# Reworking the near-diagonal score path of the gated recurrence: score levels paired two to a PSUM bank, a second attention layer, and copies on the Pool engine

A Trainium2 kernel in raw Bass, reviewed for correctness before it was run.

## The reference

~~~python
import jax, jax.numpy as jnp
from jax import lax
import numpy as np
D_MODEL = 1024
BATCH = 1
SEQ = 1024
DEPTH = 1
D_MIX = D_MODEL
D_CONV = D_MIX // 2
CONV_GROUPS = 8
CONV_WIDTH = 31
D_HGRN = D_MIX - D_CONV
HGRN_HEADS = 4
HGRN_HEAD_DIM = D_HGRN // HGRN_HEADS
HGRN_CHUNK = 64
D_IN = 2 * D_CONV + 4 * D_HGRN
PEER_HEADS = 8
PEER_KEY_DIM = 256
PEER_N_KEYS = 128
PEER_N_EXPERTS = PEER_N_KEYS * PEER_N_KEYS
PEER_TOPK = 16
PEER_BLOCK = 128
EPS = 1e-6
kernel_name = "hybrid_conv_hgrn2_peer_block"
def rmsnorm(x, g):
    xf = x.astype(jnp.float32)
    xf = xf * lax.rsqrt(jnp.mean(xf * xf, axis=-1, keepdims=True) + EPS)
    return (xf * g.astype(jnp.float32)).astype(x.dtype)
def conformer_conv(a, gate, conv_w, conv_b, norm_g, norm_b):
    bsz, s, _ = a.shape
    h = a * jax.nn.sigmoid(gate)
    h = lax.conv_general_dilated(
        h, conv_w[:, None, :].astype(h.dtype), window_strides=(1,),
        padding=[(CONV_WIDTH - 1, 0)],
        dimension_numbers=('NWC', 'WIO', 'NWC'),
        feature_group_count=D_CONV) + conv_b.astype(h.dtype)
    hf = h.astype(jnp.float32).reshape(bsz, s, CONV_GROUPS, D_CONV // CONV_GROUPS)
    mu = jnp.mean(hf, axis=-1, keepdims=True)
    var = jnp.mean(jnp.square(hf - mu), axis=-1, keepdims=True)
    hf = ((hf - mu) * lax.rsqrt(var + EPS)).reshape(bsz, s, D_CONV)
    hf = hf * norm_g.astype(jnp.float32) + norm_b.astype(jnp.float32)
    return jax.nn.silu(hf).astype(a.dtype)
def _hgrn2_chunk(state, inp):
    q, k, v, log_f = inp
    b = jnp.cumsum(log_f, axis=2)
    inter = jnp.einsum('bhtk,bhkv->bhtv', q * jnp.exp(b), state)
    tri = jnp.tril(jnp.ones((HGRN_CHUNK, HGRN_CHUNK), dtype=bool))
    diff = b[:, :, :, None, :] - b[:, :, None, :, :]
    decay = jnp.exp(jnp.where(tri[:, :, None], diff, -jnp.inf))
    scores = jnp.einsum('bhtk,bhsk,bhtsk->bhts', q, k, decay)
    intra = jnp.einsum('bhts,bhsv->bhtv', scores, v)
    b_last = b[:, :, -1, :]
    state = (jnp.exp(b_last)[..., None] * state
             + jnp.einsum('bhsk,bhsv->bhkv', k * jnp.exp(b_last[:, :, None, :] - b), v))
    return state, inter + intra
def hgrn2(q_in, f_in, i_in, g_in, lb, norm_g):
    bsz, s, _ = q_in.shape
    shp = (bsz, s, HGRN_HEADS, HGRN_HEAD_DIM)
    lbh = lb.reshape(HGRN_HEADS, HGRN_HEAD_DIM)
    z = f_in.astype(jnp.float32).reshape(shp)
    f = lbh + (1.0 - lbh) * jax.nn.sigmoid(z)
    log_f = jnp.log(f)
    k = (1.0 - lbh) * jax.nn.sigmoid(-z)
    q = jax.nn.silu(q_in.astype(jnp.float32)).reshape(shp)
    v = i_in.astype(jnp.float32).reshape(shp)
    nc = s // HGRN_CHUNK
    def to_chunks(t):
        return t.reshape(bsz, nc, HGRN_CHUNK, HGRN_HEADS, HGRN_HEAD_DIM).transpose(1, 0, 3, 2, 4)
    state0 = jnp.zeros((bsz, HGRN_HEADS, HGRN_HEAD_DIM, HGRN_HEAD_DIM), jnp.float32)
    _, o = lax.scan(_hgrn2_chunk, state0,
                    (to_chunks(q), to_chunks(k), to_chunks(v), to_chunks(log_f)))
    o = o.transpose(1, 0, 3, 2, 4).reshape(shp)
    o = o * lax.rsqrt(jnp.mean(o * o, axis=-1, keepdims=True) + EPS)
    o = o.reshape(bsz, s, D_HGRN) * norm_g.astype(jnp.float32)
    o = o * jax.nn.silu(g_in.astype(jnp.float32))
    return o.astype(q_in.dtype)
def peer(xn, w_query, sub_keys, u_tab, v_tab):
    bsz, s, d = xn.shape
    xt = xn.reshape(-1, d)
    t = xt.shape[0]
    q = (xt @ w_query).reshape(t, PEER_HEADS, 2, PEER_KEY_DIM // 2)
    sc = jnp.einsum('thpd,hpnd->thpn', q, sub_keys).astype(jnp.float32)
    s1, i1 = lax.top_k(sc[:, :, 0], PEER_TOPK)
    s2, i2 = lax.top_k(sc[:, :, 1], PEER_TOPK)
    cand = (s1[..., :, None] + s2[..., None, :]).reshape(t, PEER_HEADS, PEER_TOPK * PEER_TOPK)
    top_s, ci = lax.top_k(cand, PEER_TOPK)
    experts = (jnp.take_along_axis(i1, ci // PEER_TOPK, axis=-1) * PEER_N_KEYS
               + jnp.take_along_axis(i2, ci % PEER_TOPK, axis=-1))
    gate = jax.nn.softmax(top_s, axis=-1).astype(xn.dtype)
    nb = t // PEER_BLOCK
    def block(args):
        xb, eb, gb = args
        u = u_tab[eb]
        act = jax.nn.gelu(jnp.einsum('thkd,td->thk', u, xb), approximate=False)
        return jnp.einsum('thk,thkd->td', gb * act, v_tab[eb])
    y = lax.map(block, (xt.reshape(nb, PEER_BLOCK, d),
                        experts.reshape(nb, PEER_BLOCK, PEER_HEADS, PEER_TOPK),
                        gate.reshape(nb, PEER_BLOCK, PEER_HEADS, PEER_TOPK)))
    return y.reshape(bsz, s, d)
def setup_inputs(seed: int = 0) -> dict:
    key = jax.random.key(seed)
    ks = jax.random.split(key, 16)
    f32 = jnp.float32
    nrm = lambda k, shp, sc: jax.random.normal(k, shp, f32) * sc
    return {
        "x": jax.random.normal(ks[0], (BATCH, SEQ, D_MODEL), f32),
        "norm_mix_g": 1.0 + nrm(ks[1], (DEPTH, D_MODEL), 0.02),
        "w_in": nrm(ks[2], (DEPTH, D_MODEL, D_IN), D_MODEL ** -0.5),
        "conv_w": nrm(ks[3], (DEPTH, CONV_WIDTH, D_CONV), CONV_WIDTH ** -0.5),
        "conv_b": nrm(ks[4], (DEPTH, D_CONV), 0.02),
        "conv_norm_g": 1.0 + nrm(ks[5], (DEPTH, D_CONV), 0.02),
        "conv_norm_b": nrm(ks[6], (DEPTH, D_CONV), 0.02),
        "hgrn_lb_logits": nrm(ks[7], (DEPTH + 1, D_HGRN), 0.1),
        "hgrn_norm_g": 1.0 + nrm(ks[8], (DEPTH, D_HGRN), 0.02),
        "w_out": nrm(ks[9], (DEPTH, D_MIX, D_MODEL), D_MIX ** -0.5),
        "norm_ffn_g": 1.0 + nrm(ks[10], (DEPTH, D_MODEL), 0.02),
        "peer_w_query": nrm(ks[11], (DEPTH, D_MODEL, PEER_HEADS * PEER_KEY_DIM), D_MODEL ** -0.5),
        "peer_sub_keys": nrm(ks[12], (DEPTH, PEER_HEADS, 2, PEER_N_KEYS, PEER_KEY_DIM // 2),
                             (PEER_KEY_DIM // 2) ** -0.5),
        "peer_u": nrm(ks[13], (DEPTH, PEER_N_EXPERTS, D_MODEL), D_MODEL ** -0.5),
        "peer_v": nrm(ks[14], (DEPTH, PEER_N_EXPERTS, D_MODEL), 0.5),
        "final_norm_g": 1.0 + nrm(ks[15], (D_MODEL,), 0.02),
    }
def reference(x, norm_mix_g, w_in, conv_w, conv_b, conv_norm_g, conv_norm_b, hgrn_lb_logits,
              hgrn_norm_g, w_out, norm_ffn_g, peer_w_query, peer_sub_keys, peer_u, peer_v,
              final_norm_g):
    lb_all = jnp.cumsum(jax.nn.softmax(hgrn_lb_logits.astype(jnp.float32), axis=0), axis=0)
    splits = [D_CONV, 2 * D_CONV, 2 * D_CONV + D_HGRN, 2 * D_CONV + 2 * D_HGRN,
              2 * D_CONV + 3 * D_HGRN]
    h = x
    for l in range(DEPTH):
        xn = rmsnorm(h, norm_mix_g[l])
        proj = xn @ w_in[l]
        a, a_gate, qh, fh, ih, gh = jnp.split(proj, splits, axis=-1)
        y_conv = conformer_conv(a, a_gate, conv_w[l], conv_b[l], conv_norm_g[l], conv_norm_b[l])
        y_hgrn = hgrn2(qh, fh, ih, gh, lb_all[l], hgrn_norm_g[l])
        h = h + jnp.concatenate([y_conv, y_hgrn], axis=-1) @ w_out[l]
        h = h + peer(rmsnorm(h, norm_ffn_g[l]), peer_w_query[l], peer_sub_keys[l],
                     peer_u[l], peer_v[l])
    return rmsnorm(h, final_norm_g)
_drawn_inputs = setup_inputs
def setup_inputs(seed=0):
    import zlib
    import numpy as np
    out = dict(_drawn_inputs(seed))
    spreads = {}
    factors = {}
    for name, (base, spread) in spreads.items():
        noise = np.random.default_rng([zlib.crc32(name.encode()), seed]).standard_normal(out[name].shape)
        drawn = base * np.exp(spread * noise) if base else spread * noise
        out[name] = __import__('jax').numpy.asarray(drawn.astype(out[name].dtype))
    for name, factor in factors.items():
        out[name] = (out[name] * factor).astype(out[name].dtype)
    return out
~~~

## The kernel before

This version passed the check below.

Parts that the change does not touch are left out, as marked.

~~~python
from contextlib import ExitStack
import concourse.bass as bass
from concourse import mybir
from concourse.bass import IndirectOffsetOnAxis, ds
P = 128
T = 1024
D = 1024
TB = T // P
KC = D // P
HALF = 512
NH = T // HALF
CG = 4
TAPS = 31
PAD = TAPS - 1
GROUP = 64
CHUNK = 64
LEVELS = 6
HEADS = 8
HP = 2 * HEADS
NK = 128
TOPK = 16
SEL = HEADS * TOPK
GATHERED = 2
DENSE = TB - GATHERED
TD = DENSE * P
DHALF = TD // 2
GT = 32
CPG = 4
GROUPS = NK // CPG
PIECES = CPG
NSTAT = 16
EPS = 1e-6
BASE = 1
FOUR = 4
NEG = -3.0e38
XS = 16.0
WS = 256.0
BACK = 1.0 / (XS * WS)
ALU = mybir.AluOpType
ACT = mybir.ActivationFunctionType
# ... lines 41 to 45 left out
AX = mybir.AxisListType
PAR = {}
# ... lines 48 to 52 left out
NPAR = _at
EARLY_BANK = 4
# ... lines 55 to 57 left out
class Ring:
# ... lines 59 to 65 left out
    def high(self, act, s, turn):
        act.wait_ge(self.w_in[s], 16 * turn + 16)
        act.activation(self.wh[:, s, :], self.wf[:, s, :], ACT.Copy, scale=WS)
        act.activation(self.wf[:, s, :], self.wf[:, s, :], ACT.Copy, scale=WS).then_inc(self.w_hi, 1)
    def high_part(self, act, s, turn):
        act.wait_ge(self.w_in[s], 16 * turn + 16)
        act.activation(self.wh[:, s, :], self.wf[:, s, :], ACT.Copy, scale=WS).then_inc(self.w_hi, 1)
    def low_part(self, dve, s, item):
        dve.wait_ge(self.w_hi, item + (self.base + 1))
# ... lines 75 to 92 left out
EARLY_X = 2
# ... lines 94 to 96 left out
class NormSplit:
# ... lines 98 to 107 left out
    def out(self, t, u):
        return slice(4 * u, 4 * u + 4), slice(t * P, (t + 1) * P)
    def bank(self, t, u):
        return self.psum[:, self.banks[(2 * t + u) % 4], :]
    def square(self, act, t):
# ... lines 113 to 119 left out
    def high(self, act, t):
        for u in range(2):
            k, cols = self.out(t, u)
            act.wait_ge(self.tp_done, 2 * (self.first + t) + u + 1)
            act.activation(self.xh[:, k, cols], self.bank(t, u).rearrange("p (k n) -> p k n", k=4),
                           ACT.Copy).then_inc(self.hi_ok, 1)
    def mean(self, dve, t):
        dve.wait_ge(self.sq_done, self.first + t + 1)
# ... lines 128 to 153 left out
def hybrid_block(nc, x, const_f, const_b, const_m, const_e, params, mix_g, ffn_g, w_stream, w_v, w_out, w_q,
                 keys, u_t, u_rows, v_t, final_g, out, gates, acts, normed):
    top = ExitStack()
    with top:
        def sb(ctx, name, shape, dt):
            return ctx.enter_context(nc.sbuf_tensor(name, shape, dt))
        def sems(name):
            return top.enter_context(nc.semaphore(name))
        psum = top.enter_context(nc.psum_tensor("psum", [P, 8, HALF], F32))
# ... lines 163 to 217 left out
class Head:
# ... lines 219 to 242 left out
    def high_weight(self, act, c):
        act.wait_ge(self.w_ok, c + 1)
        act.activation(self.w_first[0][:, c, :], self.at[:, 0, c, :], ACT.Copy).then_inc(self.w_hi, 1)
    def low_weight(self, pool, c):
        pool.wait_ge(self.w_hi, c + 1)
# ... lines 248 to 264 left out
def mixer(nc, ctx, sb, sems, norms, psum, x, x_in, gain_in, spare, small, region_x, y, region_k, region_w, ident, group_mean, stat, const_b, const_m,
# ... lines 266 to 297 left out
    pad_ok = sems("pad_ok")
    lb_step = sems("lb_step")
    lb_exp = sems("lb_exp")
    ln_ok = sems("ln_ok")
    key_ok = sems("key_ok")
    conv = sems("conv")
    GATES, AS, F, Q, G = (0, 2), (1, 3), (4, 6), (6, 8), (8, 10)
    STREAM = (0, 2, 1, 3)
    BEFORE_V, V_ITEMS = F[0], KC // 2
    V_FIRST = 2 * BEFORE_V
    V_TURNS = TB // 4
    AS1_FIRST = 2 * AS[1] + 1
    def item(turn, s, before_v):
        return 2 * turn + s + (0 if before_v else V_ITEMS)
    in_glu = glu[:, :, :].rearrange("p c n -> p (c n)")[:, 0:8 * CG * P].rearrange(
        "p (i h t) -> p i h t", i=8, h=CG)
    hg_rest = hg_flat[:, :].rearrange("p (i h t) -> p i h t", i=6, h=CG)
    lev = [in_glu[:, i] for i in range(LEVELS)]
    k_end, q_beg = in_glu[:, LEVELS], in_glu[:, LEVELS + 1]
    near_k, near_q = (hg_rest[:, i] for i in range(2))
    att, k_end_t = (hg_rest[:, 2 + i] for i in range(2))
    state = [hg_rest[:, 4 + i] for i in range(2)]
    decay = sb(ctx, "hg_decay", [P, CG, 2], F32)
    LV = LEVELS + 1
    TINY, HUGE = 1e-34, 1e34
    SCORE = (0, 1, 6)
    NS = len(SCORE)
    G_BANK = 7
    G_FIRST, G_SECOND = 3, 5
    g_mm, g_out = sems("gate_mm"), sems("gate_out")
    def gate_half(n):
        c, h = divmod(n, NH)
        return G[0] + c // 2, c % 2, c, slice(h * HALF, (h + 1) * HALF)
    def unit(buf, n):
        c, h = divmod(n, NH)
        return buf[:, c, h * HALF:(h + 1) * HALF]
    C_BANK = SCORE[1]
    c_mm, c_ok = sems("center_mm"), sems("center_ok")
    init = sems("hg_init")
    x_sub, x_exp, q_mul = sems("x_sub"), sems("x_exp"), sems("q_mul")
    sc_mm, sc_ok = sems("sc_mm"), sems("sc_ok")
    kt_mm, kt_ok = sems("kt_mm"), sems("kt_ok")
    u_mm, s_ok, o_mm, o_ok = sems("u_mm"), sems("s_ok"), sems("o_mm"), sems("o_ok")
    BY_BLOCKS = 3
    CENTER_AT = 2
    TILE = 32
    LC = LV + 1
    near_att = sb(ctx, "hg_near", [P, CG, TILE], F32)
    near_m = sb(ctx, "hg_near_m", [P, LEVELS + 1, TILE], I32)
    LAST_QUERY = (1, 1)
    LAST_BANK = 3
    GATE_ITEMS = {0: (1, 0), 2: (0, 1), 4: (1, 1)}
    def bank(i):
        return psum[:, i, :].rearrange("p (h t) -> p h t", h=CG)
    def blocks(l):
        hs = CHUNK >> l
        for first in range(0, P, 2 * hs if l < BY_BLOCKS else TILE):
            if l < BY_BLOCKS:
                t = slice(first + hs, first + 2 * hs)
                yield slice(first, first + hs), t, t if l < 2 else slice(hs, 2 * hs)
            else:
                tile = slice(first, first + TILE)
                yield tile, tile, slice(0, TILE)
    def seg(ap, n):
        return ap.rearrange("p h (s i) -> p h s i", i=n)
    with nc.Block() as blk:
        @blk.sync
        def _(sp):
            def load(turn, s):
                ring.load(sp, s, w_stream[ds(turn * 2 + s, 1), :, :])
            ring.first_load(sp, w_stream)
            for i in range(EARLY_X, TB // 2):
                load_pair(sp, y, x, x_in, i)
            sp.dma_start(cm[:, :], const_m).then_inc(masks_in, 16)
            for turn in range(1, BEFORE_V):
                for s in range(2):
                    sp.wait_ge(w_lo, BASE + item(turn, s, True) - 1)
                    ring.load(sp, s, w_stream[2 * STREAM[turn] + s:2 * STREAM[turn] + s + 1, :, :])
            def load_v(j, seen):
# ... lines 377 to 418 left out
        def _(pe):
# ... lines 420 to 453 left out
            AHEAD = 3
# ... lines 455 to 472 left out
            for t in range(TB):
                a, cols = psum[:, t % 4, :], slice(t * P, (t + 1) * P)
                pe.wait_ge(proj_out[t % 4], BASE + F[1] + t // 4)
                for k in range(KC):
# ... lines 477 to 480 left out
            turns(F[1], G[0], False, V_TURNS)
            begin(pe, [sc_mm, kt_mm, u_mm, o_mm])
            pe.wait_ge(init, BASE + 1)
            pe.wait_ge(conv, BASE + CG * TAPS)
            for b in range(LAST_BANK):
                pe.wait_ge(proj_out[b], BASE + G[0] + V_TURNS)
            def gate_part(n, first, end):
# ... lines 488 to 490 left out
                    if n:
                        pe.wait_ge(g_out, n)
                for k in range(first, end):
                    row = slice(k * P, (k + 1) * P)
                    pe.matmul(psum[:, G_BANK, :], wh[:, s, row], xh[:, k, cols], start=(k == 0), stop=False)
                    pe.matmul(psum[:, G_BANK, :], wh[:, s, row], xl[:, k, cols], start=False, stop=False)
                    last = pe.matmul(psum[:, G_BANK, :], wl[:, s, row], xh[:, k, cols], start=False,
                                     stop=(k == KC - 1))
                if end == KC:
                    last.then_inc(g_mm, 1)
            for n in range(TB):
                v_blk = val[:, n, :].rearrange("p (h t) -> p h t", h=CG)
                for l in range(LV):
                    keys, queries = (lev[l], lev[l]) if l < LEVELS else (near_k, near_q)
                    pe.wait_ge(q_mul, BASE + n * (LV + 2) + (l + 1))
                    pe.wait_ge(sc_ok, BASE + n * LC + max(l + 1 - NS, 0))
                    if n and SCORE[l % NS] == C_BANK:
                        pe.wait_ge(c_ok, n)
                    for hh in range(CG):
                        for s, t, to in blocks(l):
                            last = pe.matmul(bank(SCORE[l % NS])[s, hh, to], keys[:, hh, s], queries[:, hh, t],
                                             start=True, stop=True)
                    last.then_inc(sc_mm, 1)
                pe.wait_ge(q_mul, BASE + n * (LV + 2) + (LV + 1))
                pe.wait_ge(kt_ok, BASE + n)
                for hh in range(CG):
                    last = pe.transpose(bank(2)[:, hh, :], k_end[:, hh, :], ident)
                last.then_inc(kt_mm, 1)
                gate_part(n, 0, G_FIRST)
                pe.wait_ge(kt_ok, BASE + n + 1)
                if n == 1:
                    pe.wait_ge(proj_out[LAST_BANK], BASE + G[0] + V_TURNS)
                if n >= 2:
                    pe.wait_ge(s_ok, BASE + n - 1)
                for hh in range(CG):
                    last = pe.matmul(bank(4 - n % 2)[:, hh, :], k_end_t[:, hh, :], v_blk[:, hh, :],
                                     start=True, stop=True)
                last.then_inc(u_mm, 1)
                pe.wait_ge(sc_ok, BASE + n * LC + LV)
                pe.matmul(psum[:, C_BANK, :], group_mean, unit(y, n), start=True, stop=True).then_inc(c_mm, 1)
                gate_part(n, G_FIRST, G_SECOND)
                pe.wait_ge(sc_ok, BASE + n * LC + LC)
                pe.wait_ge(o_ok, BASE + n)
                for hh in range(CG):
                    pe.matmul(bank(5)[:, hh, :], v_blk[:, hh, :], att[:, hh, :], start=(hh == 0), stop=False,
                              skip_group_check=True)
                pe.wait_ge(q_mul, BASE + n * (LV + 2) + (LV + 2))
                pe.wait_ge(s_ok, BASE + n)
                for hh in range(CG):
                    last = pe.matmul(bank(5)[:, hh, :], state[n % 2][:, hh, :], q_beg[:, hh, :], start=False,
                                     stop=True, skip_group_check=True)
                last.then_inc(o_mm, 1)
                gate_part(n, G_SECOND, KC)
        @blk.scalar
        def _(act):
            begin(act, [ring.w_hi, *proj_out, lb_exp, ln_ok])
            def high(turn, s, before_v):
                ring.high(act, s, turn + (0 if before_v else V_ITEMS // 2))
            def slices(turn, first, body, ahead, before_v, skip=0):
                for s in range(2):
                    for h in range(NH):
# ... lines 552 to 563 left out
            def silu_to(buf):
                return lambda ps, c, h: act.activation(buf[:, ds(c, 1), h * HALF:(h + 1) * HALF], ps, ACT.Silu,
                                                       scale=BACK)
            act.wait_ge(lb_step, BASE + 3)
            act.activation(tmp[2], tmp[1], ACT.Exp)
            act.activation(tmp[3], tmp[4], ACT.Exp).then_inc(lb_exp, 1)
            act.wait_ge(lb_step, BASE + 7)
            act.activation(tmp[2], lb, ACT.Sqrt)
            for i in range(TB + 2):
# ... lines 573 to 583 left out
            def high_v(j):
                act.wait_ge(w_in[j % 2], 16 * (BEFORE_V + j // 2) + 16)
                act.activation(wvh[:, 2 * j:2 * j + 2, :], wf[:, j % 2, :].rearrange("p (a n) -> p a n", a=2),
                               ACT.Copy, scale=WS)
                act.activation(wf[:, j % 2, :], wf[:, j % 2, :], ACT.Copy, scale=WS).then_inc(w_hi, 1)
            for s in range(2):
                for h in range(NH):
# ... lines 591 to 606 left out
            for t in range(TB):
                act.wait_ge(proj[t % 4], BASE + F[1] + t // 4 + 1)
                act.activation(val[:, t, :], psum[:, t % 4, :], ACT.Copy, scale=BACK).then_inc(proj_out[t % 4], 1)
                act.wait_ge(wo_in[t % 2], 16 * (t // 2) + 16)
                if t >= 2:
                    act.wait_ge(wo_out[t % 2], 32 * (t // 2))
                act.activation(wo_h[:, t % 2, :], wo_raw[:, t % 2, :], ACT.Copy, scale=WS)
                act.activation(wo_raw[:, t % 2, :], wo_raw[:, t % 2, :], ACT.Copy, scale=WS).then_inc(wo_hi, 1)
            act.wait_ge(lb_step, BASE + 7)
            for b in range(4):
                act.wait_ge(proj_out[b], BASE + F[1])
# ... lines 618 to 622 left out
            def outputs(n):
                act.wait_ge(o_mm, BASE + n + 1)
                act.activation(y[:, 4:8, ds(n * P, P)], bank(5), ACT.Copy)
                act.activation(logf[:, :, ds(n * P, P)], bank(5), ACT.Square).then_inc(o_ok, 1)
            def centered(n):
                act.wait_ge(c_mm, n + 1)
                act.activation(unit(y, n), psum[:, C_BANK, :], ACT.Copy)
                act.activation(key[:, :, ds(n * P, P)], bank(C_BANK), ACT.Square).then_inc(c_ok, 1)
            def gates(n):
                _, _, c, cols = gate_half(n)
                act.wait_ge(g_mm, n + 1)
                act.activation(gte[:, c, cols], psum[:, G_BANK, :], ACT.Copy, scale=BACK).then_inc(g_out, 1)
            def levels(n):
                b_blk = logf[:, :, ds(n * P, P)]
# ... lines 637 to 642 left out
                for l in range(LEVELS):
                    hs = CHUNK >> l
                    act.wait_ge(x_sub, BASE + n * LV + (l + 1))
                    a = seg(lev[l], 2 * hs)
                    act.activation(a[:, :, :, 0:hs], a[:, :, :, 0:hs], ACT.Exp, scale=-1.0)
                    act.activation(a[:, :, :, hs:2 * hs], a[:, :, :, hs:2 * hs], ACT.Exp).then_inc(x_exp, 1)
                    if n and l == CENTER_AT:
                        centered(n - 1)
                act.wait_ge(x_sub, BASE + n * LV + LV)
                act.activation(near_k, near_q, ACT.Exp, scale=-1.0)
                act.activation(near_q, near_q, ACT.Exp).then_inc(x_exp, 1)
# ... lines 654 to 665 left out
            def decays(n, first):
                b_blk = logf[:, :, ds(n * P, P)]
                if first:
                    last_queries()
                else:
                    levels(n)
                if not first:
                    outputs(n - 1)
                    gates(n - 1)
                act.wait_ge(o_mm, BASE + n)
                act.activation(q_beg, b_blk, ACT.Exp).then_inc(x_exp, 1)
                act.wait_ge(s_ok, BASE + n)
                act.activation(decay[:, :, 0:1], b_blk[:, :, P - 1:P], ACT.Exp).then_inc(x_exp, 1)
                for l in range(BY_BLOCKS):
                    act.wait_ge(sc_mm, BASE + n * LV + (l + 1))
                    for s, t, to in blocks(l):
                        out = att if l < 2 else near_att
                        last = act.activation(out[s, :, to], bank(SCORE[l % NS])[s, :, to], ACT.Copy)
                    last.then_inc(sc_ok, 1)
                if n == 0:
                    last_query(*LAST_QUERY)
                if n in GATE_ITEMS:
                    slot, turn = GATE_ITEMS[n]
                    ring.high_part(act, slot, first_g + turn)
                act.wait_ge(kt_mm, BASE + n + 1)
                act.wait_ge(u_mm, BASE + n)
                act.activation(k_end_t, bank(2), ACT.Copy).then_inc(kt_ok, 1)
                act.wait_ge(sc_ok, BASE + n * LC + LV)
                for first in range(0, P, TILE):
                    tile = slice(first, first + TILE)
                    last = act.activation(att[tile, :, tile], near_att[tile, :, :], ACT.Copy)
                last.then_inc(sc_ok, 1)
            first_g = (V_ITEMS + 2 * G[0]) // 2
            for n in range(TB):
                decays(n, n == 0)
            centered(TB - 1)
            outputs(TB - 1)
            gates(TB - 1)
        @blk.gpsimd
        def _(pool):
            begin(pool, [ring.w_lo, pad_ok, key_ok])
            def low(turn, s, before_v):
                ring.low(pool, s, item(turn, s, before_v))
            pool.memset(glu[:, :, 0:PAD], 0.0).then_inc(pad_ok, 1)
            pool.dma_start(restart[:, :], const_b[:, P * 8:P * 8 + T]).then_inc(restart_in, 16)
            for s in range(2):
# ... lines 712 to 719 left out
            with pool.Fori(1, AS[1]) as turn:
                for s in range(2):
                    low(turn, s, True)
            ring.low(pool, 0, AS1_FIRST - 1)
            low_v(0, AS1_FIRST)
# ... lines 725 to 733 left out
            for j in range(KC):
                pool.wait_ge(wo_hi, j + 1)
                pool.tensor_tensor(wo_l[:, j % 2, :], wo_raw[:, j % 2, :], wo_h[:, j % 2, :],
                                   ALU.subtract).then_inc(wo_lo, 1)
            pool.wait_ge(lb_step, BASE + 7)
            for b in range(4):
                pool.wait_ge(proj_out[b], BASE + F[1])
            for c in range(CG):
                pool.tensor_scalar(key[:, c, :], key[:, c, :], omlb[:, c:c + 1], 1.0,
                                   ALU.mult, ALU.mult).then_inc(key_ok, 1)
            with pool.Fori(F[1] + 1, G[0]) as turn:
                for s in range(2):
                    low(turn, s, False)
            for i in range(2):
                pool.wait_ge(wo_out[i], 32 * (KC // 2))
            pool.memset(att, 0.0)
            pool.memset(near_att[:, :, :], 0.0)
            pool.memset(state[0], 0.0).then_inc(init, 1)
            ring.low(pool, 0, item(G[0], 0, False))
            pool.tensor_scalar(hgrn_gain, param("hgrn_g"), XS, None, ALU.mult)
        @blk.vector
        def _(dve):
            begin(dve, [lb_step, conv])
            dve.tensor_tensor(group_mean, ident, group_mean, ALU.subtract)
            l0, l1 = param("lb0"), param("lb1")
            dve.tensor_tensor(tmp[0], l0, l1, ALU.max).then_inc(lb_step, 1)
            dve.wait_ge(lb_step, BASE + 1)
            dve.tensor_tensor(tmp[1], l0, tmp[0], ALU.subtract).then_inc(lb_step, 1)
            dve.tensor_tensor(tmp[4], l1, tmp[0], ALU.subtract).then_inc(lb_step, 1)
            dve.wait_ge(lb_exp, BASE + 1)
            dve.tensor_tensor(tmp[5], tmp[2], tmp[3], ALU.add).then_inc(lb_step, 1)
            dve.wait_ge(lb_step, BASE + 4)
            dve.reciprocal(tmp[0], tmp[5]).then_inc(lb_step, 1)
            dve.wait_ge(lb_step, BASE + 5)
            dve.tensor_tensor(lb, tmp[2], tmp[0], ALU.mult).then_inc(lb_step, 1)
            dve.tensor_tensor(omlb, tmp[3], tmp[0], ALU.mult).then_inc(lb_step, 1)
            for i in range(TB + 2):
                if i < TB:
# ... lines 772 to 778 left out
            dve.wait_ge(masks_in, 16)
            near, same = (cm[:, (LEVELS - 1 + i) * P:(LEVELS + i) * P] for i in range(2))
            dve.tensor_tensor(near, near, same, ALU.bitwise_or).then_inc(lb_step, 1)
            dve.wait_ge(lb_step, BASE + 8)
            masks = cm[:, :].rearrange("p (l t) -> p l t", t=P)
            for first in range(0, P, TILE):
                tile = slice(first, first + TILE)
                last = dve.tensor_copy(near_m[tile, :, :], masks[tile, :, tile])
            last.then_inc(lb_step, 1)
            def gated(pair, s):
                turn = AS[pair]
# ... lines 790 to 836 left out
            for c in range(CG):
                dve.wait_ge(ln_ok, BASE + c + 1)
                dve.tensor_tensor_scan(logf[:, c, :], restart[:, :], logf[:, c, :], 0.0, ALU.mult,
                                       ALU.add).then_inc(conv, 1)
            begin(dve, [init, x_sub, q_mul, sc_ok, s_ok])
            def exponents(n):
                b_blk = logf[:, :, ds(n * P, P)]
                if n:
                    dve.wait_ge(sc_mm, BASE + n * LV)
                for l in range(LV):
                    hs = CHUNK >> l
                    bs = seg(b_blk, 2 * hs)
                    ref = bs[:, :, :, hs - 1:hs].to_broadcast([P, CG, P // (2 * hs), 2 * hs])
                    to = lev[l] if l < LEVELS else near_q
                    dve.tensor_tensor(seg(to, 2 * hs), bs, ref, ALU.subtract).then_inc(x_sub, 1)
            def intra(n):
                q_blk = qry[:, :, ds(n * P, P)]
                k_blk = key[:, :, ds(n * P, P)]
                for l in range(LEVELS):
                    hs = CHUNK >> l
                    dve.wait_ge(x_exp, BASE + n * (LV + 3) + (l + 2))
                    a = seg(lev[l], 2 * hs)[:, :, :, 0:hs]
                    dve.tensor_tensor(a, a, seg(k_blk, 2 * hs)[:, :, :, 0:hs], ALU.mult)
                    a = seg(lev[l], 2 * hs)[:, :, :, hs:2 * hs]
                    dve.tensor_tensor(a, a, seg(q_blk, 2 * hs)[:, :, :, hs:2 * hs], ALU.mult).then_inc(q_mul, 1)
                dve.wait_ge(x_exp, BASE + n * (LV + 3) + (LV + 1))
                dve.scalar_tensor_tensor(out=near_k, in0=near_k, scalar=HUGE, in1=k_blk, op0=ALU.min, op1=ALU.mult)
                dve.scalar_tensor_tensor(out=near_q, in0=near_q, scalar=TINY, in1=q_blk, op0=ALU.max,
                                         op1=ALU.mult).then_inc(q_mul, 1)
                dve.tensor_tensor(k_end, k_end, k_blk, ALU.mult).then_inc(q_mul, 1)
                if n - 1 in GATE_ITEMS:
                    slot, turn = GATE_ITEMS[n - 1]
                    ring.low_part(dve, slot, item(G[0] + turn, slot, False))
                for l in range(BY_BLOCKS, LV):
                    dve.wait_ge(sc_mm, BASE + n * LV + (l + 1))
                    dve.wait_ge(sc_ok, BASE + n * LC + l)
                    dve.memset(decay[:, 0:1, 1:2], 0.0)
                    mask = near_m[:, l - 1:l, :].to_broadcast([P, CG, TILE])
                    dve.copy_predicated(near_att[:, :, :], mask, bank(SCORE[l % NS])[:, :, 0:TILE]).then_inc(sc_ok, 1)
                dve.wait_ge(x_exp, BASE + n * (LV + 3) + (LV + 2))
                dve.tensor_tensor(q_beg, q_beg, q_blk, ALU.mult).then_inc(q_mul, 1)
            def states(n):
                dve.wait_ge(u_mm, BASE + n + 1)
                dve.wait_ge(s_ok, BASE + n)
                dve.wait_ge(x_exp, BASE + n * (LV + 3) + (LV + 3))
                dve.wait_ge(o_mm, BASE + n)
                for hh in range(CG):
                    last = dve.scalar_tensor_tensor(out=state[(n + 1) % 2][:, hh, :], in0=state[n % 2][:, hh, :],
                                                    scalar=decay[:, hh, 0:1], in1=bank(4 - n % 2)[:, hh, :],
                                                    op0=ALU.mult, op1=ALU.add)
                last.then_inc(s_ok, 1)
            dve.wait_ge(conv, BASE + CG * TAPS + CG)
            for i in range(2):
                dve.wait_ge(wo_out[i], 32 * (KC // 2))
            exponents(0)
            dve.wait_ge(init, BASE + 1)
            dve.wait_ge(lb_step, BASE + 9)
            dve.wait_ge(key_ok, BASE + CG)
            for b in range(LAST_BANK):
# ... lines 896 to 906 left out
def project_out(nc, ctx, sb, sems, norms, psum, region_x, y, region_k, region_w, shared, param, spread_w, stash, ident, stat,
# ... lines 908 to 916 left out
    QUARTERS = HALF // P
    QUARTER = P // QUARTERS
    TILES = [slice(QUARTER * q, QUARTER * (q + 1)) for q in range(QUARTERS)]
    ROWS = [slice(QUARTER * q, QUARTER * q + NSTAT) for q in range(QUARTERS)]
# ... lines 921 to 927 left out
    ORDER = [*range(CG, 2 * CG), *range(CG)]
    UNITS = [(c, h) for h in range(NH) for c in ORDER]
    PER_HALF = len(ORDER)
# ... lines 931 to 944 left out
    with nc.Block() as blk:
# ... lines 946 to 960 left out
        def _(pe):
# ... lines 962 to 998 left out
            for t in range(TB):
# ... lines 1000 to 1023 left out
                if t == 2:
                    pe.wait_ge(scaled_ok, len(UNITS))
                if t >= 2:
                    n.transpose(pe, t - 2)
# ... lines 1028 to 1136 left out
def queries(nc, ctx, sb, sems, psum, xh, xl, ring, q_mm, w_q, next_ring, u_t, keys, scores):
# ... lines 1138 to 1146 left out
    PAIRS = HP // 2
# ... lines 1148 to 1151 left out
    with nc.Block() as blk:
        @blk.sync
        def _(sp):
            sp.dma_start(kt[:, :, :], keys).then_inc(k_in, 16)
            with sp.Fori(1, PAIRS) as pair:
                for s in range(2):
# ... lines 1158 to 1199 left out
        def _(act):
            begin(act, [q_hi], FOUR)
            def body(pair, next_high):
                for s in range(2):
                    for h in range(NH):
# ... lines 1205 to 1209 left out
                        if isinstance(pair, int) and pair == 0 and b == 0:
                            act.wait_ge(k_in, 16)
                            act.activation(kh[:, :, :], kt[:, :, :], ACT.Copy, scale=WS).then_inc(k_hi, 1)
                    next_high(act, s, pair + 1)
            body(0, ring.high)
# ... lines 1215 to 1254 left out
def select_and_activate(nc, ctx, sb, sems, psum, scores, ident, iota16, const_b, xh, xl, ring, u_t, gates, acts, rows,
                        row_gate, dot, normed, u_rows, head):
    PICK = 8
    PICKED = PICK * TB
    OCT = 8
    LANES = 2
    QUAD = OCT // 2
    ROWS = OCT // LANES
    SPREAD = TD // OCT // 2
    LEAD = 4
    ALONE = NK - PICKED - LEAD - SPREAD
    LOOP = 4
    FIRST_G = PICKED + LEAD
    LAST_G = FIRST_G + SPREAD
# ... lines 1269 to 1284 left out
    SLOT_ROWS = SEL // (NK - PICKED)
    RING = LOOP
    FEW, MANY = 2, 4
    FEW_TURNS, ALL_TURNS = 3, TB
    AHEAD = FEW * (FEW_TURNS - 1) + MANY * (ALL_TURNS - FEW_TURNS)
    FIRST_TILE = SEL // SLOT_ROWS
    SWITCH = (FIRST_TILE - AHEAD - LEAD) // LOOP
# ... lines 1292 to 1303 left out
    WIDE, NARROW = 4, 4
    CANDS = WIDE * TOPK + (TOPK - WIDE) * NARROW
# ... lines 1306 to 1328 left out
    STEPS = 26
    CAND_DONE = 17
    EXP_IN = 19
# ... lines 1332 to 1372 left out
    with nc.Block() as blk:
        @blk.sync
        def _(sp):
# ... lines 1376 to 1383 left out
            def spread(s, par, n, j):
                first = isinstance(n, int) and n == 0 and j == 0
                pick(s, par, n, j, loaded=j % 2 == 0 and not first)
                if j % 2 == 1:
# ... lines 1388 to 1390 left out
                    sp.dma_start(gates[ds(2 * n + u, 1), :, :].rearrange("a p n -> (a p) n"),
                                 tile[:, u, :, :].rearrange("p c t -> p (c t)")).then_inc(g_st[u], 16)
            def alone(s, par, j):
                if j >= ALONE - 2:
# ... lines 1395 to 1454 left out
        def _(act):
# ... lines 1456 to 1461 left out
            def pick(s, par, n, j, slot=None):
                if n is not None and j == 0:
                    after(act, step, STEPS * n - STEPS + CAND_DONE)
                    act.activation(sc[:, :, :], scores[:, ds(n, 1), :, :].rearrange("p a h n -> p (a h) n"),
                                   ACT.Copy).then_inc(sc_in, 1)
                half = half_pick(n, j)
                gelu(s, par, 0, half)
# ... lines 1469 to 1479 left out
            def keep_selection(n):
# ... lines 1481 to 1483 left out
                act.activation(picks[:, :, ds(n * P - P, P)],
                               psum[:, 7, 0:2 * P].rearrange("p (a t) -> p a t", a=2), ACT.Copy).then_inc(tp_ok, 1)
                act.activation(gate[:, ds(n * P - P, P)], psum[:, 7, 2 * P:3 * P], ACT.Copy).then_inc(tp_ok, 1)
            def spread(s, par, n, j):
                half = half_spread(n, j)
                for h in range(2):
# ... lines 1490 to 1495 left out
                    for b in range(2):
                        at = OCT * (o % 4) + 4 * b
                        act.activation(tile[:, u, :, at:at + 4].rearrange("p c t -> p t c"),
                                       psum[:, 4 + 2 * r + b, :].rearrange("p (t c) -> p t c", t=4),
                                       ACT.Copy).then_inc(g_ok, 1)
                ring.high(act, par, half + 1)
            begin(act, [tp_ok], 2)
# ... lines 1503 to 1508 left out
        def _(pool):
# ... lines 1510 to 1527 left out
            def few(s, par, n, j):
                pick(s, par, n, j, groups=FEW)
            def gather(group, index, slot, tile, used):
                after(pool, step_ok, 2 * group)
                after(pool, row_used, used)
                pool.tensor_tensor(p_spare[:, 0:1], zero[:, :], zero[:, :], ALU.add)
                pool.tensor_copy(step_rows[:, index, :],
                                 rows[:, tile, ds(SLOT_ROWS * group - SEL * tile, SLOT_ROWS)]).then_inc(step_ok, 1)
                pool.wait_ge(step_ok, 2 * group + 1)
                pool.tensor_tensor(p_spare[:, 1:2], zero[:, :], zero[:, :], ALU.add).then_inc(step_ok, 1)
                for j in range(SLOT_ROWS):
                    pool.indirect_dma_start(row[slot * SLOT_ROWS + j], None, u_rows,
                                            IndirectOffsetOnAxis(step_rows[:, index, j:j + 1], 0)).then_inc(
                                                row_in[slot], 16)
            def gather_next(q, slot, tile):
                gather(q + AHEAD, slot, slot, tile, SLOT_ROWS * q + SLOT_ROWS * (AHEAD - RING + 1))
            def spread(s, par, n, j, tile=0):
                gather_next(LOOP * n + (j + LEAD + 2), (j + 2) % RING, tile)
                ring.low(pool, par, s + 2)
# ... lines 1547 to 1562 left out
        def _(dve):
            def take(group, slot, seen, tile):
                after(dve, dot_ok, group)
                dve.wait_ge(row_in[slot], seen)
# ... lines 1567 to 1573 left out
            def take_ahead(n, groups):
# ... lines 1575 to 1578 left out
                for k in range(groups):
                    first = 1 if k < FEW else FEW_TURNS
                    take(taken + k, 2 + k, 32 * n - 32 * (first - 1), 0)
            def take_next(q, slot, turn, tile):
                seen = 32 * turn + (32 if slot < 2 else 32 * ALL_TURNS)
                take(q + AHEAD, slot, seen, tile)
# ... lines 1585 to 1700 left out
            dve.wait_ge(pre, 2 * GATHERED + 3)
            def turn(n, tile):
                for j in range(LOOP):
                    octet(n, 2 * j)
# ... lines 1705 to 1720 left out
def combine(nc, ctx, sb, sems, psum, h_acc, region_y, buffers, u_rows, v_t, normed, rows, row_gate, dot,
# ... lines 1722 to 1730 left out
    O = 2 * DENSE
    PAIRS = DENSE
    acc = [psum[:, 4 + 2 * i:6 + 2 * i, :].rearrange("p a n -> p (a n)") for i in range(GATHERED)]
    PHASE = GROUPS // 2
    U_ONE, V_FIRST = 5, 5
    V_ONE, V_LAST = SEL // PHASE, SEL // PHASE - V_FIRST
    U_DONE = SEL - PHASE * U_ONE
    PLAN_U = [(kind, k) for kind, n in (("u", U_ONE), ("first", V_FIRST)) for k in range(n)]
    PLAN_V = [("one", 0), ("one", 1), ("first", 0), ("one", 2), ("one", 3), ("first", 1), ("one", 4), ("one", 5),
              ("first", 2), ("one", 6), ("one", 7)]
    SHARE_U, SHARE_V = (2, 2, 2, 2, 1, 1), (2, 2, 2, 2, 2, 1)
    CHUNKS_U, CHUNKS_V = ((0, 3), (3, 6), (6, 8), (8, 10)), ((0, 3), (3, 6), (6, 9), (9, 11))
    N_U, N_V = len(PLAN_U), len(PLAN_V)
    assert N_U == U_ONE + V_FIRST == sum(SHARE_U) and N_V == V_ONE + V_LAST == sum(SHARE_V)
    BOTH = max(N_U, N_V)
# ... lines 1746 to 1752 left out
    TOLD = 2 + len(CHUNKS_U)
# ... lines 1754 to 1761 left out
    TILES = [*range(GATHERED, TB - 1), *range(GATHERED), TB - 1]
    SHARE_LAST, EARLY_TAKES = (2, 2, 2, 2, 1, 0), 2
# ... lines 1764 to 1778 left out
    BANKS, POOL_LOW, EARLY_LOW = 4, 2, 3
# ... lines 1780 to 1797 left out
    with nc.Block() as blk:
# ... lines 1799 to 1864 left out
        def _(act):
            def body(g, par, half, of_u):
                after(act, y_mm, O * g - O)
                for what, c in split_order(g):
                    if at_switch(g) and (what, c) == ("v", CPG - 1):
                        act.wait_ge(row_used, used(PHASE - 1, True) + U_ONE)
                        act.activation(dot[:, 1, :], dot[:, 1, :], ACT.Gelu, scale=1.0 / XS).then_inc(gelu_ok, 1)
                    if is_first(g) and (what, c) == ("v", 2):
                        act.activation(dot[:, 0, :], dot[:, 0, :], ACT.Gelu, scale=1.0 / XS).then_inc(gelu_ok, 1)
                    if what == "v":
                        act.wait_ge(v_in[c], 16 * g + 16)
                        act.activation(vh[:, par, c, :], vf[c], ACT.Copy).then_inc(v_hi, 1)
                    else:
                        if isinstance(g, int) and g == 1 and c == 0:
                            for st in head.ge_st:
                                act.wait_ge(st, 16 * NK // 2)
                        act.wait_ge(w_ok, CPG * g + (c + 1))
                        act.activation(wh[par][:, c, :], at[:, par, c, :], ACT.Copy).then_inc(w_hi, 1)
            groups(act, body)
            for i, t in enumerate(TILES):
# ... lines 1885 to 1976 left out
        def _(dve):
            def take(g, j, of_u):
# ... lines 1979 to 1985 left out
                else:
# ... lines 1987 to 1992 left out
                    dve.scalar_tensor_tensor(out=acc[tile], in0=row[j], scalar=weight[:, tile, ds(at, 1)],
                                             in1=acc[tile], op0=ALU.mult, op1=ALU.add).then_inc(row_used, 1)
            def low_v(g, c):
                dve.wait_ge(v_hi, CPG * g + c + 1)
# ... lines 1997 to 2110 left out
def kernel(**inputs):
# ... lines 2112 to 2116 left out
    args = [nc.dram_tensor(n, a.shape, mybir.dt.from_np(a.dtype), kind="ExternalInput").ap()
            for n, a in arrays.items()]
    args.append(nc.dram_tensor("out_0_dram", (T, D), F32, kind="ExternalOutput").ap())
    args.append(nc.dram_tensor("gates_dram", (TD // GT, P, NK * GT), F32, kind="Internal").ap())
    args.append(nc.dram_tensor("acts_dram", (NK, P, TD), F32, kind="Internal").ap())
    args.append(nc.dram_tensor("normed_dram", (GATHERED, P, D), F32, kind="Internal").ap())
# ... lines 2123 to 2126 left out
~~~

## The change

The four finest score levels are placed in pairs, two levels side by side in one PSUM bank, so that two masked copies on the vector engine replace four. Each pair fills two layers of a widened `near_att`. The scalar engine places layer 0 in `att`, and the otherwise idle Pool engine places layer 1 in `att_b`, which reuses the spent mask buffer `cm`. The tensor engine then adds both layers into the output bank, and the score matmuls no longer wait for the vector engine's masked copies of the same block.

~~~diff
--- before.py
+++ after.py
@@ -319,10 +319,10 @@
     state = [hg_rest[:, 4 + i] for i in range(2)]
     decay = sb(ctx, "hg_decay", [P, CG, 2], F32)
     LV = LEVELS + 1
     TINY, HUGE = 1e-34, 1e34
-    SCORE = (0, 1, 6)
-    NS = len(SCORE)
+    SCORE = (0, 1, 6, 0, 0, 1, 1)
+    COPIED = (0, 0, 0, 1, 1, 2, 2)
     G_BANK = 7
     G_FIRST, G_SECOND = 3, 5
     g_mm, g_out = sems("gate_mm"), sems("gate_out")
     def gate_half(n):
@@ -340,10 +340,13 @@
     u_mm, s_ok, o_mm, o_ok = sems("u_mm"), sems("s_ok"), sems("o_mm"), sems("o_ok")
     BY_BLOCKS = 3
     CENTER_AT = 2
     TILE = 32
-    LC = LV + 1
-    near_att = sb(ctx, "hg_near", [P, CG, TILE], F32)
+    PAIRED = (LV - BY_BLOCKS) // 2
+    MASKED = BY_BLOCKS + PAIRED
+    LC = MASKED + 1 + P // TILE
+    att_b = cm[:, 0:CG * P].bitcast(F32).rearrange("p (h t) -> p h t", h=CG)
+    near_att = sb(ctx, "hg_near", [P, CG, 2 * TILE], F32)
     near_m = sb(ctx, "hg_near_m", [P, LEVELS + 1, TILE], I32)
     LAST_QUERY = (1, 1)
     LAST_BANK = 3
     GATE_ITEMS = {0: (1, 0), 2: (0, 1), 4: (1, 1)}
@@ -356,9 +359,10 @@
                 t = slice(first + hs, first + 2 * hs)
                 yield slice(first, first + hs), t, t if l < 2 else slice(hs, 2 * hs)
             else:
                 tile = slice(first, first + TILE)
-                yield tile, tile, slice(0, TILE)
+                layer = (l - BY_BLOCKS) % 2
+                yield tile, tile, slice(layer * TILE, layer * TILE + TILE)
     def seg(ap, n):
         return ap.rearrange("p h (s i) -> p h s i", i=n)
     with nc.Block() as blk:
         @blk.sync
@@ -502,14 +506,14 @@
                 v_blk = val[:, n, :].rearrange("p (h t) -> p h t", h=CG)
                 for l in range(LV):
                     keys, queries = (lev[l], lev[l]) if l < LEVELS else (near_k, near_q)
                     pe.wait_ge(q_mul, BASE + n * (LV + 2) + (l + 1))
-                    pe.wait_ge(sc_ok, BASE + n * LC + max(l + 1 - NS, 0))
-                    if n and SCORE[l % NS] == C_BANK:
+                    pe.wait_ge(sc_ok, BASE + n * LC + COPIED[l])
+                    if n and SCORE[l] == C_BANK:
                         pe.wait_ge(c_ok, n)
                     for hh in range(CG):
                         for s, t, to in blocks(l):
-                            last = pe.matmul(bank(SCORE[l % NS])[s, hh, to], keys[:, hh, s], queries[:, hh, t],
+                            last = pe.matmul(bank(SCORE[l])[s, hh, to], keys[:, hh, s], queries[:, hh, t],
                                              start=True, stop=True)
                     last.then_inc(sc_mm, 1)
                 pe.wait_ge(q_mul, BASE + n * (LV + 2) + (LV + 1))
                 pe.wait_ge(kt_ok, BASE + n)
@@ -525,15 +529,18 @@
                 for hh in range(CG):
                     last = pe.matmul(bank(4 - n % 2)[:, hh, :], k_end_t[:, hh, :], v_blk[:, hh, :],
                                      start=True, stop=True)
                 last.then_inc(u_mm, 1)
-                pe.wait_ge(sc_ok, BASE + n * LC + LV)
+                pe.wait_ge(sc_ok, BASE + n * LC + MASKED)
                 pe.matmul(psum[:, C_BANK, :], group_mean, unit(y, n), start=True, stop=True).then_inc(c_mm, 1)
                 gate_part(n, G_FIRST, G_SECOND)
                 pe.wait_ge(sc_ok, BASE + n * LC + LC)
                 pe.wait_ge(o_ok, BASE + n)
                 for hh in range(CG):
                     pe.matmul(bank(5)[:, hh, :], v_blk[:, hh, :], att[:, hh, :], start=(hh == 0), stop=False,
+                              skip_group_check=True)
+                for hh in range(CG):
+                    pe.matmul(bank(5)[:, hh, :], v_blk[:, hh, :], att_b[:, hh, :], start=False, stop=False,
                               skip_group_check=True)
                 pe.wait_ge(q_mul, BASE + n * (LV + 2) + (LV + 2))
                 pe.wait_ge(s_ok, BASE + n)
                 for hh in range(CG):
@@ -679,9 +686,9 @@
                 for l in range(BY_BLOCKS):
                     act.wait_ge(sc_mm, BASE + n * LV + (l + 1))
                     for s, t, to in blocks(l):
                         out = att if l < 2 else near_att
-                        last = act.activation(out[s, :, to], bank(SCORE[l % NS])[s, :, to], ACT.Copy)
+                        last = act.activation(out[s, :, to], bank(SCORE[l])[s, :, to], ACT.Copy)
                     last.then_inc(sc_ok, 1)
                 if n == 0:
                     last_query(*LAST_QUERY)
                 if n in GATE_ITEMS:
@@ -689,12 +696,12 @@
                     ring.high_part(act, slot, first_g + turn)
                 act.wait_ge(kt_mm, BASE + n + 1)
                 act.wait_ge(u_mm, BASE + n)
                 act.activation(k_end_t, bank(2), ACT.Copy).then_inc(kt_ok, 1)
-                act.wait_ge(sc_ok, BASE + n * LC + LV)
+                act.wait_ge(sc_ok, BASE + n * LC + MASKED)
                 for first in range(0, P, TILE):
                     tile = slice(first, first + TILE)
-                    last = act.activation(att[tile, :, tile], near_att[tile, :, :], ACT.Copy)
+                    last = act.activation(att[tile, :, tile], near_att[tile, :, 0:TILE], ACT.Copy)
                 last.then_inc(sc_ok, 1)
             first_g = (V_ITEMS + 2 * G[0]) // 2
             for n in range(TB):
                 decays(n, n == 0)
@@ -746,12 +753,19 @@
                     low(turn, s, False)
             for i in range(2):
                 pool.wait_ge(wo_out[i], 32 * (KC // 2))
             pool.memset(att, 0.0)
+            pool.wait_ge(lb_step, BASE + 9)
+            pool.memset(att_b, 0.0)
             pool.memset(near_att[:, :, :], 0.0)
             pool.memset(state[0], 0.0).then_inc(init, 1)
             ring.low(pool, 0, item(G[0], 0, False))
             pool.tensor_scalar(hgrn_gain, param("hgrn_g"), XS, None, ALU.mult)
+            for n in range(TB):
+                for i in range(P // TILE):
+                    tile = slice(TILE * i, TILE * i + TILE)
+                    pool.wait_ge(sc_ok, BASE + n * LC + MASKED + (i + 1 if i else 0))
+                    pool.tensor_copy(att_b[tile, :, tile], near_att[tile, :, TILE:2 * TILE]).then_inc(sc_ok, 1)
         @blk.vector
         def _(dve):
             begin(dve, [lb_step, conv])
             dve.tensor_tensor(group_mean, ident, group_mean, ALU.subtract)
@@ -866,14 +880,16 @@
                 dve.tensor_tensor(k_end, k_end, k_blk, ALU.mult).then_inc(q_mul, 1)
                 if n - 1 in GATE_ITEMS:
                     slot, turn = GATE_ITEMS[n - 1]
                     ring.low_part(dve, slot, item(G[0] + turn, slot, False))
-                for l in range(BY_BLOCKS, LV):
-                    dve.wait_ge(sc_mm, BASE + n * LV + (l + 1))
-                    dve.wait_ge(sc_ok, BASE + n * LC + l)
+                for pair in range(PAIRED):
+                    l = BY_BLOCKS + 2 * pair
+                    dve.wait_ge(sc_mm, BASE + n * LV + (l + 2))
+                    dve.wait_ge(sc_ok, BASE + n * LC + (BY_BLOCKS + pair))
                     dve.memset(decay[:, 0:1, 1:2], 0.0)
-                    mask = near_m[:, l - 1:l, :].to_broadcast([P, CG, TILE])
-                    dve.copy_predicated(near_att[:, :, :], mask, bank(SCORE[l % NS])[:, :, 0:TILE]).then_inc(sc_ok, 1)
+                    mask = near_m[:, l - 1:l + 1, :].rearrange("p (a l) t -> p a (l t)", a=1).to_broadcast(
+                        [P, CG, 2 * TILE])
+                    dve.copy_predicated(near_att[:, :, :], mask, bank(SCORE[l])[:, :, 0:2 * TILE]).then_inc(sc_ok, 1)
                 dve.wait_ge(x_exp, BASE + n * (LV + 3) + (LV + 2))
                 dve.tensor_tensor(q_beg, q_beg, q_blk, ALU.mult).then_inc(q_mul, 1)
             def states(n):
                 dve.wait_ge(u_mm, BASE + n + 1)
~~~

## The check

The check is the build for the chip, then a run in the instruction-level simulator with its race detector on. The run must end, and the outputs must be finite and agree with the reference within bounds. The ways it can end:

A. it passes
B. a data race: two accesses to the same memory (SBUF, PSUM or DRAM) that nothing orders, a PSUM bank conflict among them
C. a semaphore race: a wait that different increments can meet, or an increment or clear that is not ordered with a wait and can change what the wait sees
D. deadlock or hang: instructions wait on each other for ever, whether the build finds the cycle, the simulator stops, or the run times out
E. NaN or inf turns up in an output or on the way
F. wrong values: finite, but they differ from the reference by more than the check allows
G. a read of memory that was never written or still holds another tile's data, or an access out of bounds
H. the build refuses the kernel: no space, an operand or instruction that the hardware rules do not allow, or a check of the builder such as low-precision accumulation
I. the chip stops the program with an error

## The review, before the run

The constants work out to `LV` = 7, `PAIRED` = 2, `MASKED` = 5 and `LC` = 5 + 1 + 4 = 10.

**`sc_ok` counts.** Each block gets three increments from ACT (levels 0 to 2), two from DVE, one from ACT for `att`, and four from Pool. That totals 10.
- The first five are a chain. ACT issues three in order, and DVE waits for `BASE + n * LC + (BY_BLOCKS + pair)`, which is 3 and then 4.
- After 5, ACT's increment and Pool's first increment are unordered, but no wait names 6. Pool's next wait is `MASKED + (i + 1 if i else 0)` = 7, which needs both. The following waits are 8 and 9, and PE waits for 10.
- No wait can be met by the wrong subset. `init` already sums increments from two engines (DVE's `begin` and Pool's memset).

**Pool's own order.** The four copies touch different partitions. The Trainium skill's "GPSIMD Engine Reference" says that consecutive Pool instructions do not order the cores against each other. Here every copy increments and PE waits for all four.

**PSUM banks.**
- Levels 3 and 4 go to bank 0 after `COPIED` = 1, when ACT has drained level 0. Levels 5 and 6 go to bank 1 after 2, when ACT has drained level 1.
- DVE waits for `sc_mm` at `l + 2`, so PE has finished both levels of the pair before the read. While DVE reads bank 0, PE writes bank 1.
- Level 0 of the next block waits for `(n + 1) * LC`.
- The centering matmul on bank 1 waits for 5, after the second masked copy. Levels 1, 5 and 6 of later blocks wait for `c_ok`.
- Each score matmul has `start=True`, so level 4 clears only the written-bits of level 3, not its data. The heads of one level already shared a bank in this way.
- All 128 partitions and columns 0:64 of each head are written before `copy_predicated` reads them.

**Layers and masks.** `layer` is 0, 1, 0, 1 for levels 3 to 6. The mask slice `near_m[:, l - 1:l + 1, :]` gives indices 2,3 and then 4,5, the same index per level as before. Layer 0 holds levels 2, 3 and 5, and layer 1 holds levels 4 and 6. The masks are disjoint, so the sum of both layers equals the old single layer. The merge `(l t)` is contiguous, and all operands are [128, 4, 64].

**`att_b` in `cm`.** It takes columns 0 to 511 of the seven masks. The last visible reader is the copy into `near_m`, which raises `lb_step` to its ninth step. Pool waits for `BASE + 9` before `pool.memset(att_b, 0.0)`. The memset precedes the `init` increment, so PE sees zeros outside the tiles.

**Reuse across blocks.** Pool overwrites `att_b` for n+1 only after `sc_ok` passes `(n + 1) * LC`. That needs `sc_mm` of n+1, which PE issues after its `att_b` matmuls of n. The same chain protects `near_att` from ACT's level 2 copy and from DVE.

**Accumulation in bank 5.** Only `hh == 0` of the first pass has `start=True`. The other heads overwrite on clear bits, and the `att_b` pass then adds. The state pass still closes the group.

**Deadlock.** PE's fine levels now need only ACT's first two copies, `q_mul` and, for levels 5 and 6 of later blocks, `c_ok`, all produced earlier. DVE's later `sc_mm` wait does not feed back, because `q_mul` for all levels comes before it. Pool issues `hgrn_gain` and its ring work before the new loop.

**Numerics.** There is one extra fp32 addition order. Overflowing products in masked places are still not copied.

**Least trusted.** The storage deserves the least trust. `near_att` grows by 512 bytes per partition, and `att_b` assumes that `cm` is four bytes wide and has no later user or alias. The allocation of `cm` and the free space are in omitted lines. The visible code supports int32, since `near_m` is I32 and all visible uses of `cm` end before step 9.

Chances: A 84%, B 4%, C 3%, D 2%, E 1%, F 2%, G 1%, H 3%, I 0%.

Forecast: A

## The result

The version passed the check.

## An earlier try

An earlier version of this change failed with a data race:

~~~text
PsumBankConflict: PSUM bank conflict (core 0): PE WRITE(psum) and the earlier PE WRITE(psum) both use PSUM bank 5, partitions 0-31, and nothing orders them: the earlier instruction is PE instruction #1433 and engine PE is only synchronized with PE instructions through #1408. PSUM collision: two Tensor Engine matmuls from different row tiles (stationary operands at SBUF partitions 0 and 32, tiling mode 32x128) write the same PSUM bank quadrant (partitions 0-127 and 0-127) without ordering. The PE array runs different row tiles of one tiling mode concurrently; on trn2 this is NRT error 1004 (PSUM_COLLISION) at 4 or more fp32 columns per matmul and silently wrong sums at 1-2 columns. Order the two with a semaphore wait, or put them on different banks. (neuron-cc's scheduler fences such pairs, in a pass concourse does not run; Tile serializes the accesses to each PSUM bank.)
Prior Instruction I-1513 :  PE Matmult out=[dt.float32@psum_set+2560:[[4096, 128], [1, 32]]] in=[dt.float32@hg_near_set+32:[[256, 32], [1, 32]], dt.float32@region_w_set+4096:[[8192, 32], [1, 128]]] start_tensor_calc=False stop_tensor_calc=False tile_size=(32, 128) tile_position=(0, 0) 
[cut]
~~~

From that version to this one:

~~~diff
--- before.py
+++ after.py
@@ -336,19 +336,21 @@
     init = sems("hg_init")
     x_sub, x_exp, q_mul = sems("x_sub"), sems("x_exp"), sems("q_mul")
     sc_mm, sc_ok = sems("sc_mm"), sems("sc_ok")
     kt_mm, kt_ok = sems("kt_mm"), sems("kt_ok")
     u_mm, s_ok, o_mm, o_ok = sems("u_mm"), sems("s_ok"), sems("o_mm"), sems("o_ok")
     BY_BLOCKS = 3
     CENTER_AT = 2
     TILE = 32
     PAIRED = (LV - BY_BLOCKS) // 2
-    LC = BY_BLOCKS + PAIRED + 1
+    MASKED = BY_BLOCKS + PAIRED
+    LC = MASKED + 1 + P // TILE
+    att_b = cm[:, 0:CG * P].bitcast(F32).rearrange("p (h t) -> p h t", h=CG)
     near_att = sb(ctx, "hg_near", [P, CG, 2 * TILE], F32)
     near_m = sb(ctx, "hg_near_m", [P, LEVELS + 1, TILE], I32)
     LAST_QUERY = (1, 1)
     LAST_BANK = 3
     GATE_ITEMS = {0: (1, 0), 2: (0, 1), 4: (1, 1)}
     def bank(i):
         return psum[:, i, :].rearrange("p (h t) -> p h t", h=CG)
     def blocks(l):
         hs = CHUNK >> l
@@ -522,31 +524,29 @@
                 pe.wait_ge(kt_ok, BASE + n + 1)
                 if n == 1:
                     pe.wait_ge(proj_out[LAST_BANK], BASE + G[0] + V_TURNS)
                 if n >= 2:
                     pe.wait_ge(s_ok, BASE + n - 1)
                 for hh in range(CG):
                     last = pe.matmul(bank(4 - n % 2)[:, hh, :], k_end_t[:, hh, :], v_blk[:, hh, :],
                                      start=True, stop=True)
                 last.then_inc(u_mm, 1)
-                pe.wait_ge(sc_ok, BASE + n * LC + (LC - 1))
+                pe.wait_ge(sc_ok, BASE + n * LC + MASKED)
                 pe.matmul(psum[:, C_BANK, :], group_mean, unit(y, n), start=True, stop=True).then_inc(c_mm, 1)
                 gate_part(n, G_FIRST, G_SECOND)
                 pe.wait_ge(sc_ok, BASE + n * LC + LC)
                 pe.wait_ge(o_ok, BASE + n)
                 for hh in range(CG):
                     pe.matmul(bank(5)[:, hh, :], v_blk[:, hh, :], att[:, hh, :], start=(hh == 0), stop=False,
                               skip_group_check=True)
                 for hh in range(CG):
-                    for first in range(0, P, TILE):
-                        tile = slice(first, first + TILE)
-                        pe.matmul(bank(5)[:, hh, tile], v_blk[tile, hh, :], near_att[tile, hh, TILE:2 * TILE],
-                                  start=False, stop=False, skip_group_check=True)
+                    pe.matmul(bank(5)[:, hh, :], v_blk[:, hh, :], att_b[:, hh, :], start=False, stop=False,
+                              skip_group_check=True)
                 pe.wait_ge(q_mul, BASE + n * (LV + 2) + (LV + 2))
                 pe.wait_ge(s_ok, BASE + n)
                 for hh in range(CG):
                     last = pe.matmul(bank(5)[:, hh, :], state[n % 2][:, hh, :], q_beg[:, hh, :], start=False,
                                      stop=True, skip_group_check=True)
                 last.then_inc(o_mm, 1)
                 gate_part(n, G_SECOND, KC)
         @blk.scalar
         def _(act):
@@ -691,19 +691,19 @@
                     last.then_inc(sc_ok, 1)
                 if n == 0:
                     last_query(*LAST_QUERY)
                 if n in GATE_ITEMS:
                     slot, turn = GATE_ITEMS[n]
                     ring.high_part(act, slot, first_g + turn)
                 act.wait_ge(kt_mm, BASE + n + 1)
                 act.wait_ge(u_mm, BASE + n)
                 act.activation(k_end_t, bank(2), ACT.Copy).then_inc(kt_ok, 1)
-                act.wait_ge(sc_ok, BASE + n * LC + (LC - 1))
+                act.wait_ge(sc_ok, BASE + n * LC + MASKED)
                 for first in range(0, P, TILE):
                     tile = slice(first, first + TILE)
                     last = act.activation(att[tile, :, tile], near_att[tile, :, 0:TILE], ACT.Copy)
                 last.then_inc(sc_ok, 1)
             first_g = (V_ITEMS + 2 * G[0]) // 2
             for n in range(TB):
                 decays(n, n == 0)
             centered(TB - 1)
             outputs(TB - 1)
@@ -748,22 +748,29 @@
             for c in range(CG):
                 pool.tensor_scalar(key[:, c, :], key[:, c, :], omlb[:, c:c + 1], 1.0,
                                    ALU.mult, ALU.mult).then_inc(key_ok, 1)
             with pool.Fori(F[1] + 1, G[0]) as turn:
                 for s in range(2):
                     low(turn, s, False)
             for i in range(2):
                 pool.wait_ge(wo_out[i], 32 * (KC // 2))
             pool.memset(att, 0.0)
+            pool.wait_ge(lb_step, BASE + 9)
+            pool.memset(att_b, 0.0)
             pool.memset(near_att[:, :, :], 0.0)
             pool.memset(state[0], 0.0).then_inc(init, 1)
             ring.low(pool, 0, item(G[0], 0, False))
             pool.tensor_scalar(hgrn_gain, param("hgrn_g"), XS, None, ALU.mult)
+            for n in range(TB):
+                for i in range(P // TILE):
+                    tile = slice(TILE * i, TILE * i + TILE)
+                    pool.wait_ge(sc_ok, BASE + n * LC + MASKED + (i + 1 if i else 0))
+                    pool.tensor_copy(att_b[tile, :, tile], near_att[tile, :, TILE:2 * TILE]).then_inc(sc_ok, 1)
         @blk.vector
         def _(dve):
             begin(dve, [lb_step, conv])
             dve.tensor_tensor(group_mean, ident, group_mean, ALU.subtract)
             l0, l1 = param("lb0"), param("lb1")
             dve.tensor_tensor(tmp[0], l0, l1, ALU.max).then_inc(lb_step, 1)
             dve.wait_ge(lb_step, BASE + 1)
             dve.tensor_tensor(tmp[1], l0, tmp[0], ALU.subtract).then_inc(lb_step, 1)
             dve.tensor_tensor(tmp[4], l1, tmp[0], ALU.subtract).then_inc(lb_step, 1)
~~~

## Which parts matter

Each of these was run through the same check:

- the change without its part at lines 693 to 750 (from `act.wait_ge(sc_ok, BASE + n * LC + LV)`) of the kernel before: was refused by the build ("AssertionError: activation free size mismatch: AP[0] has 128 elements per partition, AP[1] has 256 elements per partition /   line 198, in hybrid_block: shared = mixer(nc, ctx, sb, sems, norms, psum, x, x_in, gain_in, spare, small, region_x, region_y, region_k, region_w, ident, group_mean, /   line 551, in mixer: @blk.scalar")

## Why

The version passed, so the account below rests on that pass, on the earlier try and on the one run with a part left out.

**Bank 5 and the row tiles.** This is the place the evidence decides best. The earlier try added layer 1 with 32-row matmuls, `v_blk[tile, hh, :]` against `near_att[tile, hh, TILE:2 * TILE]`. The checker refused two of them, with stationary operands at partitions 0 and 32, as different row tiles writing one bank with nothing ordering them. This version uses `v_blk[:, hh, :]` and `att_b[:, hh, :]`, full 128-partition operands, so there is only one row tile. The price is a full-size second layer that must be zero outside its diagonal tiles.

**The zeros of `att_b`.** `att_b` lies over columns 0 to 511 of `cm`. `pool.wait_ge(lb_step, BASE + 9)` holds the memset until the last copy into `near_m`, the ninth step. With `BASE + 8` this wait would no longer order the memset after those copies; whether Pool's earlier waits already do depends on omitted lines. Masks 2 and 3, used by levels 3 and 4, lie in that range (not run). The memset precedes the Pool `init` increment. PE waits for `BASE + 1` there before its score matmuls, so the Pool copies, which wait on their results through `sc_ok`, also come later.

**`sc_ok`.** A block has ten increments: three from ACT, two from DVE, one more from ACT for `att`, and four from Pool. `LC` = 5 + 1 + 4 = 10 matches. After 5, ACT's increment and Pool's first may come in either order, but no wait names 6. Pool's second copy waits for 7, which needs both, and PE waits for 10.

ACT's wait therefore could not stay at `LV`. In ACT's code the wait comes before its own increment for `att`. With the old `LV` = 7, ACT would need 7 while the count could reach only 6, because Pool's second copy also waits for 7. Both would stop (not run on its own). The run without the part starting at that line stopped earlier: the build found 128 elements against 256, since `att[tile, :, tile]` holds 4 × 32 per partition and `near_att[tile, :, :]` now holds 4 × 64. It shows that a slice of `TILE` columns is needed there, and nothing about the wait or the other lines of that part.

**Score banks.** `SCORE` sends levels 3 and 4 to bank 0 and levels 5 and 6 to bank 1. `COPIED` makes PE wait for ACT's copy of level 0 before level 3, and of level 1 before level 5. A smaller value at index 5 would let PE write bank 1 while ACT might still read it (not run). DVE waits for `sc_mm` at `l + 2`, so both levels of a pair are complete before the masked copy. The centering matmul on bank 1 waits for `MASKED`, after DVE's second copy.

**Values.** `start=True` on level 4 clears written-bits in a bank that holds level 3, but not data. The Trainium skill's "PSUM — Partial Sum Buffer" states this. In bank 5 only `hh == 0` of the first pass has `start=True`, so the `att_b` pass adds.

**Next block.** PE's level 0 waits for `(n + 1) * LC`. In PE's program it stands after the `att_b` matmuls of block n. Pool's next copy needs five increments beyond that count, so it cannot overwrite `att_b` too early.

**Not settled.** No run removed a single wait, so which waits are strictly necessary is shown only by counting. Whether Pool's waits between its copies on disjoint partitions were needed is also open. No timing is shown.

## On a chip

The pass comes from the simulator, and no run on a chip is shown. The Trainium skill's "GPSIMD Engine Reference" says that Pool's cores do not wait for one another between instructions; the four copies touch different partitions and PE waits for all four increments, so the code appears to cover this. Whether the Pool copies lose time to VectorE on the shared SBUF port is open.

## The review in hindsight

The review was right. The deciding step was the `sc_ok` count: ten increments per block, with the remark that ACT's increment and Pool's first are unordered "but no wait names 6", and that Pool's wait for 7 needs both. The second was tying the `att_b` memset to the ninth `lb_step` and to `init`.

There is one real gap. Under "Accumulation in bank 5" it checked only the start flags and the closing of the group. It did not ask whether successive matmuls into that bank come from different row tiles, which is where the earlier try failed. The code answers it: `v_blk[:, hh, :]` and `att_b[:, hh, :]` both span all 128 partitions. The letter did not depend on it, but a reader following the same steps on the earlier version could have missed its fault.

The storage that the review trusted least, `att_b` in `cm` and the larger `near_att`, caused no failure in the check.

## What to carry to other kernels

When several matmuls accumulate into one PSUM bank, check the start partitions of their stationary operands as well as the start flags. Slices at different 32-row positions can run concurrently, and the race detector refused two of them on one bank quadrant with nothing ordering them. A full-height operand with zeros outside the wanted tiles was the way round this here; with it, check that the zeros are written after the last use of any reused buffer and before the first read. When another engine joins a shared counting semaphore, recount every wait on it. Check every slice of a buffer whose shape changed: the build refused an activation whose element counts differed, but equal counts can still name the wrong columns.
